# Moving 32 more latent tokens from the gathered expert path to the dense path: the dense width, its job schedule and its memory overlay

A Trainium2 kernel in raw Bass, reviewed for correctness before it was run.

## The reference

~~~python
import jax
import jax.numpy as jnp
from jax import lax
import numpy as np
D_MODEL = 1024
BATCH = 1
SEQ = 128
DEPTH = 2
DEC_BATCH = 1
DEC_SEQ = 512
PAST_LEN = 128
GRID_W = 64
HEAD_DIM = 64
N_HEADS_A = 8
N_KV_HEADS = 2
Q_PER_KV = N_HEADS_A // N_KV_HEADS
N_HEADS_R = 8
D_ATTN = N_HEADS_A * HEAD_DIM
D_KV = N_KV_HEADS * HEAD_DIM
D_RWKV = N_HEADS_R * HEAD_DIM
WINDOW = 128
BLOCK = 128
ROPE_BASE = 10000.0
DECAY_RANK = 64
ICLR_RANK = 64
GATE_RANK = 128
CONV_W = 3
DECAY_SCALE = 0.606531
GN_EPS = 64e-5
N_KEYS = 128
N_EXPERTS = N_KEYS * N_KEYS
PEER_HEADS = 8
PEER_TOPK = 16
D_QUERY = 256
HALF_Q = D_QUERY // 2
PEER_CHUNK = 128
N_MOD = 6
EPS = 1e-6
NEG_INF = -1e30
D_IN = D_ATTN + 2 * D_KV + 3 * D_RWKV + 2 * DECAY_RANK + 2 * ICLR_RANK + GATE_RANK
kernel_name = "hybrid_dit_swa_rwkv7_peer_step"
def _rms(x, g):
    xf = x.astype(jnp.float32)
    y = xf * lax.rsqrt(jnp.mean(xf * xf, axis=-1, keepdims=True) + EPS)
    return (y * g.astype(jnp.float32)).astype(x.dtype)
def _split_proj(z):
    sizes = (D_ATTN, D_KV, D_KV, 3 * D_RWKV, 2 * DECAY_RANK, 2 * ICLR_RANK, GATE_RANK)
    out = []
    o = 0
    for s in sizes:
        out.append(z[..., o:o + s])
        o += s
    return out
def _axial_rope(x):
    T = x.shape[1]
    rows = T // GRID_W
    row = jnp.repeat(jnp.arange(rows), GRID_W).astype(jnp.float32)
    col = jnp.tile(jnp.arange(GRID_W), rows).astype(jnp.float32)
    half = HEAD_DIM // 2
    quarter = half // 2
    freqs = ROPE_BASE ** (-jnp.arange(quarter, dtype=jnp.float32) / quarter)
    def rot(xa, pos):
        ang = pos[:, None] * freqs[None, :]
        cos = jnp.cos(ang)[None, :, None, :]
        sin = jnp.sin(ang)[None, :, None, :]
        x1 = xa[..., :quarter].astype(jnp.float32)
        x2 = xa[..., quarter:].astype(jnp.float32)
        return jnp.concatenate([x1 * cos - x2 * sin, x1 * sin + x2 * cos], axis=-1)
    out = jnp.concatenate([rot(x[..., :half], row), rot(x[..., half:], col)], axis=-1)
    return out.astype(x.dtype)
def _attend(q, k, v, valid, sink):
    s = jnp.einsum('bqgrd,bkgd->bgrqk', q, k).astype(jnp.float32) * (HEAD_DIM ** -0.5)
    if valid is not None:
        s = jnp.where(valid[None, None, None], s, NEG_INF)
    B, G, R, Q = s.shape[:4]
    sk = jnp.broadcast_to(sink.astype(jnp.float32)[None, :, :, None, None], (B, G, R, Q, 1))
    p = jax.nn.softmax(jnp.concatenate([s, sk], axis=-1), axis=-1)[..., :-1]
    return jnp.einsum('bgrqk,bkgd->bqgrd', p.astype(v.dtype), v)
def _context_attention(q, k, v, sink):
    B, S = q.shape[:2]
    nb = S // BLOCK
    qb = jnp.moveaxis(q.reshape(B, nb, BLOCK, N_KV_HEADS, Q_PER_KV, HEAD_DIM), 1, 0)
    out = lax.map(lambda qi: _attend(qi, k, v, None, sink), qb)
    return jnp.moveaxis(out, 0, 1).reshape(B, S, D_ATTN)
def _latent_attention(q, k, v, ck, cv, sink):
    B, T = q.shape[:2]
    P = ck.shape[1]
    nb = T // BLOCK
    pad = ((0, 0), (BLOCK, BLOCK), (0, 0), (0, 0))
    kp = jnp.pad(k, pad)
    vp = jnp.pad(v, pad)
    qb = jnp.moveaxis(q.reshape(B, nb, BLOCK, N_KV_HEADS, Q_PER_KV, HEAD_DIM), 1, 0)
    qoff = jnp.arange(BLOCK)
    koff = jnp.arange(3 * BLOCK) - BLOCK
    ctx_valid = jnp.ones((BLOCK, P), dtype=bool)
    def blk(args):
        qi, i = args
        start = i * BLOCK
        kl = lax.dynamic_slice_in_dim(kp, start, 3 * BLOCK, axis=1)
        vl = lax.dynamic_slice_in_dim(vp, start, 3 * BLOCK, axis=1)
        qpos = start + qoff
        kpos = start + koff
        band = (jnp.abs(qpos[:, None] - kpos[None, :]) <= WINDOW) & (kpos[None, :] >= 0) & (kpos[None, :] < T)
        valid = jnp.concatenate([band, ctx_valid], axis=1)
        return _attend(qi, jnp.concatenate([kl, ck], axis=1), jnp.concatenate([vl, cv], axis=1), valid, sink)
    out = lax.map(blk, (qb, jnp.arange(nb)))
    return jnp.moveaxis(out, 0, 1).reshape(B, T, D_ATTN)
def _centred_conv(x, w):
    T = x.shape[1]
    r = CONV_W // 2
    xp = jnp.pad(x, ((0, 0), (r, r), (0, 0)))
    out = xp[:, 0:T] * w[0]
    for j in range(1, CONV_W):
        out = out + xp[:, j:j + T] * w[j]
    return out
def _rwkv_step(S, inp):
    r, w, kk, a, k, v = inp
    sk = jnp.einsum('bdhvk,bdhk->bdhv', S, kk)
    S = S * w[..., None, :] - sk[..., :, None] * (kk * a)[..., None, :] + v[..., :, None] * k[..., None, :]
    return S, jnp.einsum('bdhvk,bdhk->bdhv', S, r)
def _rwkv(rkv, wd, ad, gd, s0, p):
    B, T, _ = rkv.shape
    rkv = _centred_conv(rkv, p['conv_rkv'])
    r, k, v = rkv[..., :D_RWKV], rkv[..., D_RWKV:2 * D_RWKV], rkv[..., 2 * D_RWKV:]
    wd = wd.reshape(B, T, 2, DECAY_RANK)
    ad = ad.reshape(B, T, 2, ICLR_RANK)
    w = jnp.exp(-DECAY_SCALE * jax.nn.sigmoid(p['w0'] + jnp.einsum('btdr,drc->btdc', jnp.tanh(wd), p['w2'])))
    a = jax.nn.sigmoid(p['a0'] + jnp.einsum('btdr,drc->btdc', ad, p['a2']))
    kk = (k * p['k_k']).reshape(B, T, N_HEADS_R, HEAD_DIM).astype(jnp.float32)
    kk = kk * lax.rsqrt(jnp.sum(kk * kk, axis=-1, keepdims=True) + EPS)
    kmod = k[:, :, None, :] * (1.0 + (a - 1.0) * p['k_a'])
    def per_dir(t):
        return t.reshape(B, T, 2, N_HEADS_R, HEAD_DIM)
    def shared(t):
        return jnp.broadcast_to(t.reshape(B, T, 1, N_HEADS_R, HEAD_DIM), (B, T, 2, N_HEADS_R, HEAD_DIM))
    def to_scan(t):
        t = jnp.stack([t[:, :, 0], jnp.flip(t[:, :, 1], axis=1)], axis=2)
        return jnp.moveaxis(t, 1, 0).astype(jnp.float32)
    xs = (to_scan(shared(r)), to_scan(per_dir(w)), to_scan(shared(kk)),
          to_scan(per_dir(a)), to_scan(per_dir(kmod)), to_scan(shared(v)))
    s_final, y = lax.scan(_rwkv_step, s0.astype(jnp.float32), xs)
    y = jnp.moveaxis(y, 0, 1)
    y = y[:, :, 0] + jnp.flip(y[:, :, 1], axis=1)
    mu = jnp.mean(y, axis=-1, keepdims=True)
    var = jnp.mean(jnp.square(y - mu), axis=-1, keepdims=True)
    yn = ((y - mu) * lax.rsqrt(var + GN_EPS)).reshape(B, T, D_RWKV)
    yn = (yn * p['ln_x_g'].astype(jnp.float32) + p['ln_x_b'].astype(jnp.float32)).astype(rkv.dtype)
    rh = r.reshape(B, T, N_HEADS_R, HEAD_DIM)
    kh = k.reshape(B, T, N_HEADS_R, HEAD_DIM)
    vh = v.reshape(B, T, N_HEADS_R, HEAD_DIM)
    bonus = (jnp.sum(rh * kh * p['r_k'], axis=-1, keepdims=True) * vh).reshape(B, T, D_RWKV)
    gate = jax.nn.sigmoid(gd) @ p['g2']
    return (yn + bonus) * gate, s_final.astype(rkv.dtype)
def _token_mixers(h, p, ck, cv, cstate):
    B, T, _ = h.shape
    q, k, v, rkv, wd, ad, gd = _split_proj(h @ p['w_in'])
    q = _rms(q.reshape(B, T, N_HEADS_A, HEAD_DIM), p['q_norm'])
    k = _rms(k.reshape(B, T, N_KV_HEADS, HEAD_DIM), p['k_norm'])
    v = v.reshape(B, T, N_KV_HEADS, HEAD_DIM)
    sink = p['sink'].reshape(N_KV_HEADS, Q_PER_KV)
    if ck is None:
        attn = _context_attention(q, k, v, sink)
        s0 = jnp.zeros((B, 2, N_HEADS_R, HEAD_DIM, HEAD_DIM), jnp.float32)
    else:
        attn = _latent_attention(_axial_rope(q), _axial_rope(k), v, ck, cv, sink)
        s0 = cstate
    rw, s_final = _rwkv(rkv, wd, ad, gd, s0, p)
    out = jnp.concatenate([attn, rw], axis=-1) @ p['w_out']
    if ck is None:
        return out, (k, v, s_final)
    return out, None
def _peer(h, p):
    B, T, D = h.shape
    n = B * T
    x = h.reshape(n, D)
    q = (x @ p['w_query']).reshape(n, PEER_HEADS, 2, HALF_Q)
    s = jnp.einsum('nhcq,ckq->nhck', q, p['sub_keys']).astype(jnp.float32)
    sv, si = lax.top_k(s, PEER_TOPK)
    cand = (sv[:, :, 0, :, None] + sv[:, :, 1, None, :]).reshape(n, PEER_HEADS, PEER_TOPK * PEER_TOPK)
    cidx = (si[:, :, 0, :, None] * N_KEYS + si[:, :, 1, None, :]).reshape(n, PEER_HEADS, PEER_TOPK * PEER_TOPK)
    top_s, top_j = lax.top_k(cand, PEER_TOPK)
    eidx = jnp.take_along_axis(cidx, top_j, axis=-1)
    g = jax.nn.softmax(top_s, axis=-1).astype(h.dtype)
    nc = n // PEER_CHUNK
    xc = x.reshape(nc, PEER_CHUNK, D)
    ec = eidx.reshape(nc, PEER_CHUNK, PEER_HEADS * PEER_TOPK)
    gc = g.reshape(nc, PEER_CHUNK, PEER_HEADS * PEER_TOPK)
    u_tab = p['expert_u']
    v_tab = p['expert_v']
    def chunk(args):
        xi, ei, gi = args
        act = jax.nn.gelu(jnp.einsum('ced,cd->ce', u_tab[ei], xi))
        return jnp.einsum('ce,ced->cd', gi * act, v_tab[ei])
    y = lax.map(chunk, (xc, ec, gc))
    return y.reshape(B, T, D)
def _layer(x, cond, p, ck, cv, cstate):
    mod = jax.nn.silu(cond) @ p['w_mod'] + p['b_mod']
    sh1, sc1, g1, sh2, sc2, g2 = jnp.split(mod, N_MOD, axis=-1)
    h = _rms(x, p['norm1']) * (1.0 + sc1) + sh1
    out, ctx = _token_mixers(h, p, ck, cv, cstate)
    x = x + g1 * out
    h = _rms(x, p['norm2']) * (1.0 + sc2) + sh2
    x = x + g2 * _peer(h, p)
    return x, ctx
def setup_inputs(seed: int = 0) -> dict:
    key = jax.random.key(seed)
    ks = jax.random.split(key, 40)
    def nrm(k, shape, scale):
        return scale * jax.random.normal(k, shape, jnp.float32)
    centre = jnp.zeros((CONV_W,), jnp.float32).at[CONV_W // 2].set(1.0)
    return {
        'x_prompt': nrm(ks[0], (BATCH, SEQ, D_MODEL), 1.0),
        'x_sample': nrm(ks[1], (DEC_BATCH, DEC_SEQ, D_MODEL), 1.0),
        'cache_k': nrm(ks[2], (DEC_BATCH, DEPTH, PAST_LEN, N_KV_HEADS, HEAD_DIM), 1.0),
        'cache_v': nrm(ks[3], (DEC_BATCH, DEPTH, PAST_LEN, N_KV_HEADS, HEAD_DIM), 1.0),
        'state_rwkv': nrm(ks[4], (DEC_BATCH, DEPTH, 2, N_HEADS_R, HEAD_DIM, HEAD_DIM), 0.3),
        'c': nrm(ks[5], (DEC_BATCH, D_MODEL), 1.0),
        'c_ctx': nrm(ks[6], (D_MODEL,), 1.0),
        'w_mod': nrm(ks[7], (DEPTH, D_MODEL, N_MOD * D_MODEL), 0.5 * D_MODEL ** -0.5),
        'b_mod': nrm(ks[8], (DEPTH, N_MOD * D_MODEL), 0.02),
        'norm1': 1.0 + nrm(ks[9], (DEPTH, D_MODEL), 0.05),
        'norm2': 1.0 + nrm(ks[10], (DEPTH, D_MODEL), 0.05),
        'w_in': nrm(ks[11], (DEPTH, D_MODEL, D_IN), D_MODEL ** -0.5),
        'q_norm': 1.0 + nrm(ks[12], (DEPTH, HEAD_DIM), 0.05),
        'k_norm': 1.0 + nrm(ks[13], (DEPTH, HEAD_DIM), 0.05),
        'sink': nrm(ks[14], (DEPTH, N_HEADS_A), 0.5),
        'conv_rkv': centre[None, :, None] + nrm(ks[15], (DEPTH, CONV_W, 3 * D_RWKV), 0.2),
        'w0': nrm(ks[16], (DEPTH, 2, D_RWKV), 1.0),
        'w2': nrm(ks[17], (DEPTH, 2, DECAY_RANK, D_RWKV), DECAY_RANK ** -0.5),
        'a0': nrm(ks[18], (DEPTH, 2, D_RWKV), 0.5),
        'a2': nrm(ks[19], (DEPTH, 2, ICLR_RANK, D_RWKV), ICLR_RANK ** -0.5),
        'g2': nrm(ks[20], (DEPTH, GATE_RANK, D_RWKV), GATE_RANK ** -0.5),
        'k_k': 0.85 + nrm(ks[21], (DEPTH, D_RWKV), 0.05),
        'k_a': 1.0 + nrm(ks[22], (DEPTH, D_RWKV), 0.05),
        'r_k': nrm(ks[23], (DEPTH, N_HEADS_R, HEAD_DIM), 0.1),
        'ln_x_g': 1.0 + nrm(ks[24], (DEPTH, D_RWKV), 0.05),
        'ln_x_b': nrm(ks[25], (DEPTH, D_RWKV), 0.02),
        'w_out': nrm(ks[26], (DEPTH, D_MODEL, D_MODEL), D_MODEL ** -0.5),
        'w_query': nrm(ks[27], (DEPTH, D_MODEL, PEER_HEADS * D_QUERY), D_MODEL ** -0.5),
        'sub_keys': nrm(ks[28], (DEPTH, 2, N_KEYS, HALF_Q), HALF_Q ** -0.5),
        'expert_u': nrm(ks[29], (DEPTH, N_EXPERTS, D_MODEL), D_MODEL ** -0.5),
        'expert_v': nrm(ks[30], (DEPTH, N_EXPERTS, D_MODEL), PEER_HEADS ** -0.5),
    }
def reference(x_prompt, x_sample, cache_k, cache_v, state_rwkv, c, c_ctx, w_mod, b_mod, norm1, norm2,
              w_in, q_norm, k_norm, sink, conv_rkv, w0, w2, a0, a2, g2, k_k, k_a, r_k, ln_x_g, ln_x_b,
              w_out, w_query, sub_keys, expert_u, expert_v):
    cond_ctx = c_ctx[None, None, :]
    cond_lat = c[:, None, :]
    yp = x_prompt
    ys = x_sample
    ks_out, vs_out, ss_out = [], [], []
    for i in range(DEPTH):
        p = {
            'w_mod': w_mod[i], 'b_mod': b_mod[i], 'norm1': norm1[i], 'norm2': norm2[i],
            'w_in': w_in[i], 'q_norm': q_norm[i], 'k_norm': k_norm[i], 'sink': sink[i],
            'conv_rkv': conv_rkv[i], 'w0': w0[i], 'w2': w2[i], 'a0': a0[i], 'a2': a2[i],
            'g2': g2[i], 'k_k': k_k[i], 'k_a': k_a[i], 'r_k': r_k[i],
            'ln_x_g': ln_x_g[i], 'ln_x_b': ln_x_b[i], 'w_out': w_out[i],
            'w_query': w_query[i], 'sub_keys': sub_keys[i],
            'expert_u': expert_u[i], 'expert_v': expert_v[i],
        }
        yp, ctx = _layer(yp, cond_ctx, p, None, None, None)
        ks_out.append(ctx[0])
        vs_out.append(ctx[1])
        ss_out.append(ctx[2])
        ys, _ = _layer(ys, cond_lat, p, cache_k[:, i], cache_v[:, i], state_rwkv[:, i])
    new_cache_k = jnp.stack(ks_out, axis=1)
    new_cache_v = jnp.stack(vs_out, axis=1)
    new_state_rwkv = jnp.stack(ss_out, axis=1)
    return (yp, ys, new_cache_k, new_cache_v, new_state_rwkv)
_drawn_inputs = setup_inputs
def setup_inputs(seed=0):
    import zlib
    import numpy as np
    out = dict(_drawn_inputs(seed))
    spreads = {}
    factors = {'cache_k': 3.29,
     'cache_v': 2.732,
     'state_rwkv': 8.0,
     'norm2': 2.788,
     'q_norm': 8.0,
     'sink': 64.0,
     'k_k': 4.193,
     'ln_x_g': 5.019,
     'ln_x_b': 8.0}
    for name, (base, spread) in spreads.items():
        noise = np.random.default_rng([zlib.crc32(name.encode()), seed]).standard_normal(out[name].shape)
        drawn = base * np.exp(spread * noise) if base else spread * noise
        out[name] = jnp.asarray(drawn.astype(out[name].dtype))
    for name, factor in factors.items():
        out[name] = (out[name] * factor).astype(out[name].dtype)
    return out
~~~

## The kernel before

This version passed the check below.

Parts that the change does not touch are left out, as marked.

~~~python
from contextlib import ExitStack, contextmanager
import numpy as np
import concourse.bass as bass
from concourse import mybir
F32 = mybir.dt.float32
F32R = mybir.dt.float32r
BF16 = mybir.dt.bfloat16
U32 = mybir.dt.uint32
ALU = mybir.AluOpType
ACT = mybir.ActivationFunctionType
AX = mybir.AxisListType
P = 128
D = 1024
KB = D // P
CTX, LAT = 128, 512
DENSE = 448
T = CTX + LAT
TILES = T // P
LTILES = LAT // P
HALF = T // 2
LAYERS = 2
HD = 64
HEADS = 8
D_R = 512
RB = D_R // P
IN_BLOCKS = 21
Q_BLOCKS = 16
OUT_BLOCKS = 8
W_BLOCKS = IN_BLOCKS + OUT_BLOCKS + Q_BLOCKS
Z_K, Z_V, Z_RKV, Z_WD, Z_AD, Z_GD = 4, 5, 6, 18, 19, 20
N_KEYS = 128
TOPK = 16
EPS = 1e-6
GN_EPS = 64e-5
DECAY = 0.606531
CHUNK = 64
CHUNKS = T // CHUNK
LEVELS = 6
N_MASKS = 5 + LEVELS
MIN_F32 = -3.0e38
FIRST_SEM = 110
SEGMENTS = ((0, 0, CTX), (1, CTX, T))
STAGES = []
_PV = [("norm1", KB), ("norm2", KB), ("q_norm", 1), ("k_norm", 1), ("conv", 36), ("a0", 8),
       ("k_k", 4), ("k_a", 4), ("r_k", 4), ("ln_g", 4), ("ln_b", 4), ("b_mod", 48), ("sink", 8), ("w0", 8)]
PV = {}
# ... lines 47 to 50 left out
NPV = _at
@contextmanager
def stage(nc, *names):
    sems = [nc.alloc_semaphore(n, num=FIRST_SEM + i) for i, n in enumerate(names)]
    STAGES.append(names[0])
    with nc.Block(name="stage_%s_%d" % (names[0], len(STAGES)), no_gpsimd_drain=True) as block:
        yield (block, *sems)
    nc.all_engine_barrier(sems_to_clear=range(FIRST_SEM, FIRST_SEM + len(sems)))
    for sem in sems:
        nc.release_semaphore(sem)
# ... lines 61 to 78 left out
def prologue(nc, s):
    CH = 4
    N = LAYERS * 48 // CH
    W = CH * P
    U = 3
    with ExitStack() as mem:
        cond = mem.enter_context(nc.sbuf_tensor("cond", [P, KB, 2], F32))
        tanh_c = mem.enter_context(nc.sbuf_tensor("tanh_c", [P, KB, 2], F32))
        w = mem.enter_context(nc.sbuf_tensor("mod_w", [P, U, KB, W], F32))
        w_hi = mem.enter_context(nc.sbuf_tensor("mod_w_hi", [P, U, KB, W], F32R))
        w_lo = mem.enter_context(nc.sbuf_tensor("mod_w_lo", [P, U, KB, W], F32R))
        rows = mem.enter_context(nc.sbuf_tensor("mod_rows", [4, U, W], F32))
        ps = mem.enter_context(nc.psum_tensor("mod_ps", [4, U, W], F32))
        ps_t = mem.enter_context(nc.psum_tensor("mod_ps_t", [P, LAYERS * 48 * 4], F32))
        names = ["cond_in", "ident_in", "pv_in", "x_in", "const_in", "w_in0", "w_in1", "w_in2", "tanhed",
                 "silu", "hi", "split", "done", "rows_ready", "turned", "chain"]
        with stage(nc, *["p_" + n for n in names]) as (block, *sems):
# ... lines 96 to 98 left out
            def _(sp):
# ... lines 100 to 106 left out
                for n in range(U, N):
                    sp.wait_ge(e["split"], n - U + 1)
                    load(n)
                    if n == 8:
                        sp.dma_start(s.pv[:], s.d["pv"][0]).then_inc(e["pv_in"], 16)
                        for dst, src in ((s.ones, s.d["ones"]), (s.blk, s.d["blk"])):
                            sp.dma_start(dst[:], src).then_inc(e["const_in"], 16)
                sp.dma_start(s.x[:], s.d["x_in"]).then_inc(e["x_in"], 16)
                sp.wait_ge(e["const_in"], 32)
# ... lines 116 to 196 left out
def rms_modulate(nc, s, name, gain, shift, hi, lo):
    with ExitStack() as mem:
        h = mem.enter_context(nc.sbuf_tensor(name + "_h" + s.run, [P, 3, T], F32))
        total = mem.enter_context(nc.sbuf_tensor(name + "_total" + s.run, [P, T], F32))
        r = mem.enter_context(nc.sbuf_tensor(name + "_r" + s.run, [P, TILES], F32))
        sums = mem.enter_context(nc.psum_tensor(name + "_sums" + s.run, [P, 512], F32))
        wide = mem.enter_context(nc.psum_tensor(name + "_wide" + s.run, [P, 2, 512], F32))
        spare = mem.enter_context(nc.psum_tensor(name + "_spare" + s.run, [P, 512], F32))
# ... lines 205 to 275 left out
def mixer_input(nc, s, layer, hi, lo, cum):
    order = [Z_AD, Z_WD] + [Z_RKV + 4 + b for b in range(4)] + [Z_RKV + 8 + b for b in range(4)] + \
            [Z_RKV + b for b in range(4)] + [Z_K, 0, 1, 2, 3, Z_V, Z_GD]
    N, BEHIND = len(order), 3
    FIRST = {name: order.index(n) for name, n in (("k", Z_RKV + 4), ("v", Z_RKV + 8), ("r", Z_RKV), ("qk", Z_K))}
# ... lines 281 to 292 left out
    with ExitStack() as mem:
        def sb(name, shape, dt=F32):
            return mem.enter_context(nc.sbuf_tensor("mi_" + name + s.run, shape, dt))
# ... lines 296 to 305 left out
        ps = mem.enter_context(nc.psum_tensor("mi_ps" + s.run, [P, 2, 2, 512], F32))
        side = mem.enter_context(nc.psum_tensor("mi_side" + s.run, [P, 2, 2, 512], F32))
# ... lines 308 to 680 left out
def attention(nc, s, layer):
    with ExitStack() as mem:
        def sb(name, shape):
            return mem.enter_context(nc.sbuf_tensor("at_" + name + s.run, shape, F32))
# ... lines 685 to 693 left out
        with mem.enter_context(ExitStack()) as inner:
            ps = inner.enter_context(nc.psum_tensor("rope_ps" + s.run, [P, 5, LAT], F32))
            ps_v = inner.enter_context(nc.psum_tensor("rope_psv" + s.run, [P, 2, 4 * P], F32))
            with stage(nc, "rope_loaded", "rope_kv_out", "rope_rotated", "rope_v_ready", "rope_cos",
# ... lines 698 to 700 left out
                def _(sp):
                    for dst, src in ((rope, s.d["rope"]), (swap, s.d["swap"]),
                                     (ck, s.d["cache_k"][bass.ds(layer, 1)].rearrange("a p n -> p (a n)")),
                                     (cv, s.d["cache_v"][bass.ds(layer, 1)].rearrange("a p n -> p (a n)"))):
                        sp.dma_start(dst[:], src).then_inc(loaded, 16)
                    sp.dma_start(mask[:], s.d["masks"].rearrange("m p n -> p m n")).then_inc(mask_in, 16)
                    sp.dma_start(s.d["kv_out"][bass.ds(layer, 1)].rearrange("a p b n -> p (a b) n"),
# ... lines 708 to 764 left out
        SLOTS, PART = 3, HEADS // 2
        N = 2 * TILES
# ... lines 767 to 769 left out
        ps_s = mem.enter_context(nc.psum_tensor("at_ps_s" + s.run, [P, 4, 4 * P], F32))
        ps_t = mem.enter_context(nc.psum_tensor("at_ps_t" + s.run, [P, 2, 4 * P], F32))
        ps_o = mem.enter_context(nc.psum_tensor("at_ps_o" + s.run, [P, 2, 4, P], F32))
        with stage(nc, "at_scores", "at_masked", "at_negated", "at_top", "at_exp", "at_den", "at_inverse",
                   "at_probs", "at_pt_ready", "at_pt_taken", "at_out", "at_out_taken") as \
                (block, scores, masked, negated, top_ready, exped, den_ready, inverse, probs, pt_ready, pt_taken,
                 out_ready, out_taken):
            def half(n):
                return slice((n % 2) * HD, (n % 2) * HD + HD)
            def tile(part):
# ... lines 780 to 901 left out
def rwkv_stream(nc, s, w, d):
# ... lines 903 to 916 left out
    W = home["W"].rearrange("p (n b t) -> p n b t", n=3, t=P)
# ... lines 918 to 936 left out
def rwkv_scan(nc, s, w, layer):
# ... lines 938 to 943 left out
    with stage(nc, *["r%d_%s" % (d, n) for d in range(2) for n in names]) as (block, *sems):
# ... lines 945 to 957 left out
        def first_state(st, i):
            return st.init if i == 1 - st.d else st.state[0]
        def by_head(st, bank, half):
            return st.ps[:, bank:bank + 2, 256 * half:256 * half + 256].rearrange("p h (b t) -> p h b t", b=RB)
        def pairs(ap):
            return ap.rearrange("p (h b) t -> p h b t", h=2)
        @block.scalar
        def _(act):
            def decays(st, i):
# ... lines 967 to 971 left out
                for dst, at, sign in ((st.W_ex, outer, -DECAY), (st.W_inv, inner, DECAY), (st.W_in, inner, -DECAY)):
                    nc.scalar.activation(dst.rearrange("p b (c t) -> p b c t", c=2), st.cum[:, :, c:c + 2, at:at + CHUNK],
                                         ACT.Exp, scale=sign).then_inc(e["w_ready"], 1)
            def tokens(st, i, n, dst, sign):
                act.wait_ge(st.e["tr_done"], 3 * i + n)
                for q in range(2):
# ... lines 978 to 1005 left out
        def _(pool):
            def rk(st, i, n):
# ... lines 1008 to 1014 left out
                dst, a, b = ((st.kT, st.W_inv, st.kmod), (st.rT, st.W_in, s.rkv[:, 0:4, :]))[n]
                nc.gpsimd.tensor_tensor(dst, a, b[:, :, token(st, i)], ALU.mult).then_inc(e["rk_ready"], 1)
            for n in range(2):
                for st in streams:
# ... lines 1019 to 1028 left out
        def _(dve):
            v = nc.vector
            def ab(st, i):
# ... lines 1032 to 1037 left out
                v.tensor_tensor(st.bT, st.W_inv, st.kka[:, :, token(st, i)], ALU.mult).then_inc(e["ab_ready"], 1)
            def cut(dst, src, mask, done):
                v.tensor_tensor(pairs(dst), src, mask, ALU.mult).then_inc(done, 1)
            def corner(st, i, lv):
                dve.wait_ge(st.e["q_done"], LEVELS * i + lv)
# ... lines 1043 to 1126 left out
        def _(pe):
            mm, tr = nc.tensor.matmul, nc.tensor.transpose
            def rows(n):
                return slice(CHUNK * n, CHUNK * n + CHUNK)
            def pair_product(st, bank, half, left, right):
                for b in range(RB):
                    for h, c in quads:
# ... lines 1134 to 1152 left out
            def twin_product(st, left, right):
# ... lines 1154 to 1156 left out
                return last
            def to_tokens(st, src):
                for b in range(RB):
                    last = tr(st.ps[:, 2 + b // 2, 256 + b % 2 * P:256 + b % 2 * P + P], src[:, b, :], s.ident[:])
# ... lines 1161 to 1259 left out
def rwkv(nc, s, layer, cum):
    with ExitStack() as work:
        def wb(name, *shape):
            return work.enter_context(nc.sbuf_tensor("rw_" + name + s.run, [P, *shape], F32))
# ... lines 1264 to 1282 left out
        w.ps = work.enter_context(nc.psum_tensor("rw_ps" + s.run, [P, 8, 512], F32))
        with stage(nc, "rw_loaded") as (block, loaded):
            @block.sync
            def _(sp):
                for dst, src in ((w.masks, s.d["r_masks"]), (w.ident2, s.d["ident2"])):
                    sp.dma_start(dst[:], src).then_inc(loaded, 16)
                sp.wait_ge(loaded, 32)
        rwkv_scan(nc, s, w, layer)
def finish_mixer(nc, s, layer, hi, lo):
# ... lines 1292 to 1294 left out
    U = 4
    def column(name, n):
        return s.pvs(name)[:, n:n + 1]
    def halves(ap):
        return ap.rearrange("p (q n) -> p q n", q=2)
    def half(ap, q):
        return ap[:, q * HALF:(q + 1) * HALF]
    with ExitStack() as mem:
        raw = mem.enter_context(nc.sbuf_tensor("fm_raw" + s.run, [P, U, KB, P], F32))
        w_hi = mem.enter_context(nc.sbuf_tensor("fm_w_hi" + s.run, [P, U, KB, P], F32R))
        w_lo = mem.enter_context(nc.sbuf_tensor("fm_w_lo" + s.run, [P, U, KB, P], F32R))
        sel = mem.enter_context(nc.sbuf_tensor("fm_sel" + s.run, [P, 52], F32))
        ps = mem.enter_context(nc.psum_tensor("fm_ps" + s.run, [P, 2, 2, 512], F32))
        side = mem.enter_context(nc.psum_tensor("fm_side" + s.run, [P, 2, 2, 512], F32))
# ... lines 1309 to 1312 left out
        with stage(nc, *["fm_" + n for n in names]) as (block, *sems):
# ... lines 1314 to 1335 left out
            def _(pe):
                mm = nc.tensor.matmul
                def mean(b):
# ... lines 1339 to 1342 left out
                    last.then_inc(e["mean"], 1)
                def gate(b):
                    if b == 0:
                        pe.wait_ge(e["g2_in"], 16)
# ... lines 1347 to 1351 left out
                    for q in range(2):
                        last = mm(gate_ps[b % 2][:, q, 0:HALF], g2[:, b * P:(b + 1) * P], half(gd, q), start=True, stop=True)
                    last.then_inc(e["gate"], 1)
                def sums():
                    pe.wait_ge(e["sel_in"], 32)
# ... lines 1357 to 1362 left out
                def widen(b):
# ... lines 1364 to 1367 left out
                    for q in range(2):
                        pe.wait_ge(e["root"], q + 1)
                        mm(side[:, b % 2, q, 0:HALF], wide[0:8, b * P:(b + 1) * P], half(root, q), start=True,
                           stop=True).then_inc(e["wide"], 1)
                def project_block(n, blocks):
# ... lines 1373 to 1393 left out
                for b in range(RB):
                    mean(b)
                gate(0)
                sums()
                gate(1)
                gate(2)
                gate(3)
                project_block(0, range(0, 4))
                widen(0)
# ... lines 1403 to 1412 left out
            def _(act):
# ... lines 1414 to 1421 left out
                def take_gate(b):
                    act.wait_ge(e["gate"], b + 1)
                    nc.scalar.activation(halves(gate_g[:, b, :]), gate_ps[b % 2][:, :, 0:HALF], ACT.Copy,
                                         scale=column("ln_g", b)).then_inc(e["gate_g"], 1)
# ... lines 1426 to 1435 left out
                for q in range(2):
                    act.wait_ge(e["ms"], q + 1)
                    nc.scalar.activation(half(root, q), half(root, q), ACT.Sqrt).then_inc(e["sqrt"], 1)
                take_gate(1)
                take_gate(2)
# ... lines 1441 to 1468 left out
            def _(dve):
# ... lines 1470 to 1484 left out
                def gated_bonus(b):
                    dve.wait_ge(e["gate"], b + 1)
                    dve.wait_ge(e["gate_g"], b + 1)
                    dve.wait_ge(e["bonus_in"], 16)
# ... lines 1489 to 1492 left out
                for q in range(2):
                    v.tensor_scalar(half(root, q), ps[0:8, 0, q, 0:HALF], 1.0 / HD, GN_EPS, ALU.mult,
                                    ALU.add).then_inc(e["ms"], 1)
                gated_bonus(1)
                for q in range(2):
                    dve.wait_ge(e["sqrt"], q + 1)
                    v.reciprocal(half(root, q), half(root, q)).then_inc(e["root"], 1)
                gated_bonus(2)
                gated_bonus(3)
                for b in range(RB):
                    dve.wait_ge(e["scaled"], b + 1)
                    for q in range(2):
                        dve.wait_ge(e["wide"], 2 * b + q + 1)
                        v.tensor_tensor(half(product[:, b, :], q), half(scaled[:, b, :], q), side[:, b % 2, q, 0:HALF],
                                        ALU.mult).then_inc(e["normed"], 1)
                    if b >= 1:
# ... lines 1509 to 1520 left out
def query_scores(nc, s, layer, hi, lo, best, best_f, u_raw, banks):
    U, N = 2, Q_BLOCKS
    with ExitStack() as mem:
        def sb(name, shape, dt=F32):
            return mem.enter_context(nc.sbuf_tensor("qry_" + name + s.run, shape, dt))
# ... lines 1526 to 1532 left out
        s.x_away, s.u_first = (nc.alloc_semaphore(n, num=FIRST_SEM - 2 + k) for k, n in enumerate(("x_away", "u_first")))
# ... lines 1534 to 1640 left out
def experts(nc, s, layer, norm, query):
    H, K = HEADS, TOPK
    SLOTS = H * K
    B, S, N = 4, 2, 16
    QUADS = N // B
    LEAD, ROWS = 20, 3
    CHUNKS = P // N
    TURN = ROWS * CHUNKS
    X = LAT - DENSE
    BLOCK, G = P // 4, 3
    FIRST_CHUNKS = CHUNKS - X // N
    ALL_CHUNKS = DENSE // N
    ALL_GROUPS = DENSE // B
    HALF_GROUPS = BLOCK // B
    HALVES = DENSE // BLOCK
    TAIL = LEAD + ALL_CHUNKS * ROWS
    PIECE = 32
    PIECES = P // PIECE
    R, A = 4, 4
    U, AHEAD = 7, 4
    JOBS = SLOTS + X * SLOTS // P
    X_JOBS = JOBS - SLOTS
    CTX_JOBS = range(X_JOBS // 2, X_JOBS // 2 + SLOTS)
    modulate_next = layer + 1 < LAYERS
    POOL_LOW = (1, 3)
    OWN_LOW = tuple(r for r in range(R) if r not in POOL_LOW)
    EARLY_DOTS = 6
    bounds = [EARLY_DOTS]
    for c in range(ALL_CHUNKS):
        bounds.append(bounds[-1] + (3 if c < FIRST_CHUNKS else 5 + c % 2))
    dots_of = [range(bounds[c], bounds[c + 1]) for c in range(ALL_CHUNKS)]
    LAST_DOTS = 6
    late_dots = range(bounds[-1], JOBS)
    TURN_AT, WEIGHTS_AT = 13, (9, 18)
    def tile_of(c):
        return LTILES if c < FIRST_CHUNKS else 1 + (c - FIRST_CHUNKS) // CHUNKS
    def column_of(c):
        return c * N if c < FIRST_CHUNKS else (c - FIRST_CHUNKS) % CHUNKS * N
    def token_of(c):
        return DENSE - FIRST_CHUNKS * N + c * N if c < FIRST_CHUNKS else (c - FIRST_CHUNKS) * N
    def sums_of(r):
        return range((r - 2) * 3 // 2, (r - 1) * 3 // 2) if r >= 2 else range(0)
    room = s.x[:].rearrange("p b t -> p (b t)")
    whole = ExitStack()
    with ExitStack() as mem:
        def sb(name, shape, dt=F32):
            return mem.enter_context(nc.sbuf_tensor("tk_" + name + s.run, shape, dt))
        hi, lo = sb("h2_hi", [P, KB, T], F32R), sb("h2_lo", [P, KB, T], F32R)
        norm(hi, lo)
        u_raw = sb("u_raw", [P, 3, KB, P])
        u_hi, u_lo = sb("u_hi", [P, 2, KB, P], F32R), sb("u_lo", [P, 2, KB, P], F32R)
        act_e = sb("act_e", [P, 2, DENSE])
        picked, gate, dots = sb("picked", [P, JOBS], U32), sb("gate", [P, JOBS]), sb("dots", [P, JOBS])
        fetched, h_x = sb("fetched", [P, U - 1, D]), sb("h_x", [P, D])
        shape = [P, TILES, 2 * HEADS, TOPK]
        best, best_f = sb("best", shape), sb("best_f", shape, BF16)
        ps = whole.enter_context(nc.psum_tensor("ex_ps" + s.run, [P, 8, 512], F32))
        query(hi, lo, best, best_f, u_raw, ps)
        one_hot = sb("one_hot", [P, 2, 2, QUADS, P, B], BF16)
        iota_b, ranks_b = sb("iota_b", [P, P, B], BF16), sb("ranks_b", [P, K], BF16)
        top, top_i = sb("top", [P, H, K]), sb("top_i", [P, H, K], U32)
        slot = sb("slot", [P, 2, H, K], BF16)
        ghk = sb("ghk", [P, 3, SLOTS])
        den, idle = sb("den", [P, H]), sb("idle", [P, 1])
        num_hk, g_hk = sb("num_hk", [P, 2, P], BF16), sb("g_hk", [P, DENSE])
        grid = sb("grid", [P, G, P, BLOCK])
    cand = room[:, 0:H * K * K].rearrange("p (h a) -> p h a", h=H)
    hot = room[:, 0:H * K * K // 2].bitcast(BF16).rearrange("p (h a b) -> p h a b", h=H, a=K)
    slot_i = room[:, 1024:1280].bitcast(U32).rearrange("p (c h k) -> p c h k", c=2, h=H)
    on_j = room[:, 2048:3072].rearrange("p (u t n) -> p u t n", u=S, t=B)
    on_i = room[:, 3072:4096].rearrange("p (u t n) -> p u t n", u=S, t=B)
    iota = room[:, 2048:2176]
    sc = room[:, 4096:4736].rearrange("p (m n) -> p m n", m=TILES)
    val = room[:, 4736:4816].rearrange("p (m n) -> p m n", m=TILES)
    idx = room[:, 4816:4896].bitcast(U32).rearrange("p (m n) -> p m n", m=TILES)
    number = room[:, 1280:1408]
    number_i = room[:, 1408:1536].bitcast(U32)
    rows = [fetched[:, k] for k in range(U - 1)] + [room[:, 4096:5120]]
    with ExitStack() as mem:
        def sb(name, shape, dt=F32):
            return mem.enter_context(nc.sbuf_tensor("ex_" + name + s.run, shape, dt))
        sum_c, sum_x = sb("sum_c", [P, D]), sb("sum_x", [P, D])
        a1 = sb("a1", [P, A, DENSE])
        sb("spare", [P, 6400])
        g1 = sb("g1", [P, HALVES, A, BLOCK])
        sb("apart", [P, 6272])
        sb("kept", [P, 3 * JOBS + U * D])
        v_raw, a0, g0 = sb("v_raw", [P, R, D]), sb("a0", [P, A, DENSE]), sb("g0", [P, HALVES, A, BLOCK])
        wa = sb("wa", [P, 2, DENSE])
        v_hi, v_lo = sb("v_hi", [P, R, D], F32R), sb("v_lo", [P, R, D], F32R)
        wa_hi, wa_lo = sb("wa_hi", [P, R, DENSE], F32R), sb("wa_lo", [P, R, DENSE], F32R)
    a, g_in = (a0, a1), (g0, g1)
    with ExitStack() as mem:
        ps_a = ps[:, 0:2, 0:DENSE]
        ps_hx = ps[:, 4:6, :].rearrange("p q n -> p (q n)")
        ps_h = ps[:, 2:4, :].rearrange("p q n -> p (q n)")
        ps_g = ps[:, 4:6, :].rearrange("p u (n t) -> p u n t", t=B)
        ps_t = ps[:, 6, 0:3 * P].rearrange("p (k n) -> p k n", k=3)
        score_ps = ps[:, 4:8, :].rearrange("p (c b) (m n) -> p c (b m) n", c=2, n=N_KEYS)
        ps_c = ps[:, 0:2, :].rearrange("p q (b n) -> p (q b) n", n=P)
        ps_x = ps[:, 2, :].rearrange("p (b n) -> p b n", n=X)
        names = ["u_in0", "u_in1", "u_in2", "u_hi", "u_split", "a_done", "gelu", "a_out0", "a_out1", "iota_in", "pv_in",
                 "chain", "late", "exp_in", "exped", "chosen", "turned", "copied", "hot", "spread", "grid_ps", "taken",
                 "stored0", "stored1", "stored2", "h_tok", "hx_tok", "hx_in", "picked", "row0", "row1", "row2", "row3", "row4", "row5", "row6", "dotted", "dots_gelu", "gated",
                 "summed", "x_in0", "x_in1", "v_in0", "v_in1", "v_in2", "v_in3", "ag_in0", "ag_in1", "v_hi", "v_split", "v_low",
                 "wa", "wa_hi", "wa_split", "y_done", "y_last", "y_used", "turned_c"]
        with stage(nc, *["ex_" + n for n in names]) as (block, *sems):
# ... lines 1748 to 1755 left out
            def _(sp):
# ... lines 1757 to 1764 left out
                def put(q, i):
                    sp.wait_ge(e["taken"], S + (q + 1) * HALF_GROUPS)
                    sp.dma_start(s.d["grid"][i * PIECE // A:(i + 1) * PIECE // A, :, (q - FIRST_CHUNKS * N // BLOCK) % HALVES].rearrange("g j r t -> j g (r t)"),
                                 grid[:, q % G, i * PIECE:(i + 1) * PIECE].rearrange("p (g r) t -> p g (r t)", r=A)
                                 ).then_inc(stored[q % G], 16)
# ... lines 1770 to 1821 left out
            def _(pe):
                def row(base, at, blocks):
# ... lines 1824 to 1828 left out
                    for kb in blocks:
                        last = matmul_latent(nc, ps_a[:, k], u_hi[:, k, kb], u_lo[:, k, kb], hi[:, kb, CTX:CTX + DENSE], lo[:, kb, CTX:CTX + DENSE],
                                             kb == 0, kb == KB - 1)
                    if blocks[-1] == KB - 1:
# ... lines 1833 to 1840 left out
                def turn(n):
                    pe.wait_ge(e["chosen"], n)
                    for n in range(3):
                        last = nc.tensor.transpose(ps_t[:, n, :], ghk[:, n, :], s.ident[:])
                    last.then_inc(e["turned"], 1)
                def chunk(base, groups, c):
# ... lines 1847 to 1857 left out
                def second(turn, r, blocks):
# ... lines 1859 to 1863 left out
                    for b in blocks:
# ... lines 1865 to 1868 left out
                        if first and b == 0:
                            pe.wait_ge(e["gelu"], N_KEYS)
                        c = slice(b * P, (b + 1) * P)
                        last = matmul_latent(nc, ps[:, b, 0:DENSE], v_hi[:, k, c], v_lo[:, k, c], wa_hi[:, k], wa_lo[:, k], first, final)
                        if final:
                            last.then_inc(e["y_last"], 1)
# ... lines 1875 to 1892 left out
                pe.wait_ge(e["hx_in"], 1)
                for c in range(FIRST_CHUNKS):
                    if c == 1:
                        turn(2)
                    chunk(0, 0, c)
                with pe.Fori(0, LTILES - 2) as m:
                    for c in range(CHUNKS):
                        if c == CHUNKS - 1:
                            turn(m + 3)
                        chunk(m * TURN, m * (P // B), FIRST_CHUNKS + c)
                for c in range(ALL_CHUNKS - CHUNKS, ALL_CHUNKS):
                    chunk(0, 0, c)
# ... lines 1905 to 1927 left out
            def _(act):
# ... lines 1929 to 1944 left out
                def weights(m):
                    act.wait_ge(e["exp_in"], m + 1)
                    nc.scalar.activation(ghk[:, 2, :], ghk[:, 2, :], ACT.Exp).then_inc(e["exped"], 1)
                def widen(n):
                    c, q, u = n // QUADS, n % QUADS, n % S
# ... lines 1950 to 1990 left out
                for c in range(ALL_CHUNKS):
                    r, n = LEAD + c * ROWS, c * QUADS
                    widen(n + 1)
                    if c == 2:
                        weights(2)
                    if c >= FIRST_CHUNKS and column_of(c) == 5 * N and tile_of(c) < LTILES - 1:
                        weights(2 + tile_of(c))
                    take(n)
# ... lines 1999 to 2030 left out
            def _(pool):
# ... lines 2032 to 2036 left out
                def fetch(n):
                    k, of = n % U, n % JOBS
                    if n == CTX_JOBS.start:
                        pool.wait_ge(e["picked"], 2)
                    if n >= JOBS + U:
                        pool.wait_ge(e["summed"], n - U - JOBS + 1)
                    elif n >= U:
                        pool.wait_ge(e["dotted"], n - U + 1)
                    nc.gpsimd.indirect_dma_start(rows[k], None, s.d["rows_u" if n < JOBS else "expert_rows"],
                                                 bass.IndirectOffsetOnAxis(ap=picked[:, of:of + 1], axis=0)).then_inc(row_in[k], 16)
                def low_v(r):
                    pool.wait_ge(e["v_hi"], r + 1)
                    nc.gpsimd.tensor_tensor(v_lo[:, r % R], v_raw[:, r % R], v_hi[:, r % R].bitcast(F32),
                                            ALU.subtract).then_inc(e["v_low"], 1)
                for r in range(LEAD + 2):
                    low(r)
                    if r == TURN_AT + 2:
                        pool.wait_ge(e["picked"], 1)
                        for n in range(AHEAD):
                            fetch(n)
                    if r > TURN_AT + 2 and r - TURN_AT - 3 < EARLY_DOTS:
                        fetch(r - TURN_AT - 3 + AHEAD)
                for n in range(LEAD - TURN_AT - 1, EARLY_DOTS):
                    fetch(n + AHEAD)
                for c in range(ALL_CHUNKS):
# ... lines 2062 to 2086 left out
            def _(dve):
# ... lines 2088 to 2092 left out
                def search(m, place):
                    g = ghk[:, 2, :].rearrange("p (h k) -> p h k", k=K)
                    pairs = best[:, m].rearrange("p (h c) k -> p h c k", c=2)
                    pairs_f = best_f[:, m].rearrange("p (h c) k -> p h c k", c=2)
# ... lines 2097 to 2121 left out
                    def numbers(c):
                        link(v.tensor_tensor(hot, bcast(slot[:, c], 3, K), bcast(bcast(ranks_b[:], 1, K), 1, H), ALU.is_equal))
                        link(v.tensor_tensor(hot, hot, bcast(pairs_f[:, :, c, :], 2, K), ALU.mult))
                        link(v.tensor_reduce(ghk[:, c, :].rearrange("p (h k) -> p h k", k=K), hot, AX.X, ALU.add))
                    def shares():
                        dve.wait_ge(e["exped"], place + 1)
# ... lines 2128 to 2132 left out
                    def keep():
                        dve.wait_ge(e["turned"], 1 if place == 0 else max(place, 2))
                        v.tensor_copy(num_hk[:], ps_t[:, 0:2])
                        n = DENSE - (m - 1) * P if m == LTILES else P
                        link(v.tensor_copy(g_hk[:, (m - 1) * P:(m - 1) * P + n], ps_t[:, 2, 0:n]))
                    def count():
                        link(v.tensor_scalar(number, ghk[:, 0], float(P), float(layer * N_KEYS * P), ALU.mult, ALU.add))
                    def pick():
                        shares()
                        v.tensor_tensor(gate[:, CTX_JOBS.start:CTX_JOBS.stop].rearrange("p (h k) -> p h k", k=K), g,
                                        bcast(den[:], 2, K), ALU.mult)
                        count()
                        ins = v.tensor_tensor(picked[:, CTX_JOBS.start:CTX_JOBS.stop], number, ghk[:, 1], ALU.add)
                        ins.then_inc(e["picked"], 1)
                        dve.wait_ge(e["picked"], 2)
                    def pick_x():
                        count()
                        link(v.tensor_tensor(number_i, number, ghk[:, 1], ALU.add))
                        dve.wait_ge(e["chosen"], 1)
                        half = X_JOBS // 2
                        for k in range(2):
                            to = slice(CTX_JOBS.stop * k, CTX_JOBS.stop * k + half)
                            for src, dst, at in ((P - X, 0, 0), (P - X // 2, X // 2, 0), (P - X, P - X, X_JOBS),
                                                 (P - X // 2, P - X // 2, X_JOBS)):
                                cols, n = slice(at + k * half, at + k * half + half), X // 2
                                v.tensor_copy(gate[dst:dst + n, to], ghk[src:src + n, 2, cols])
                                last = v.tensor_copy(picked[dst:dst + n, to], number_i[src:src + n, cols])
                        last.then_inc(e["picked"], 1)
                        dve.wait_ge(e["picked"], 1)
                    first = [lambda: (candidates(), top16((0, 1))), lambda: top16((2, 3)), lambda: top16((4, 5)),
                             lambda: (top16((6, 7)), ranks()), lambda: numbers(0), lambda: numbers(1)]
                    return first + ([pick] if m == 0 else [normalise, pick_x, keep] if m == LTILES else [normalise, keep])
                def one_hots(c):
                    if c >= 2:
                        dve.wait_ge(e["spread"], (c - 1) * QUADS)
                    at = column_of(c)
                    for n in range(2):
                        last = v.tensor_tensor(one_hot[:, c % 2, n], bcast(iota_b[:], 1, QUADS),
                                               bcast(num_hk[:, n, at:at + N].rearrange("p (q t) -> p q t", t=B), 2, P), ALU.is_equal)
                    last.then_inc(e["hot"], 1)
                def dot(n):
                    row, h = rows[n % U], ps_h if n in CTX_JOBS else h_x[:]
                    dve.wait_ge(row_in[n % U], n // U * 16 + 16)
                    if n == 0:
                        dve.wait_ge(e["hx_in"], 1)
                    if n == CTX_JOBS.start:
                        dve.wait_ge(e["h_tok"], 1)
                    v.tensor_tensor_reduce(row, row, h, 1.0, 0.0, ALU.mult, ALU.add, dots[:, n:n + 1]).then_inc(e["dotted"], 1)
# ... lines 2181 to 2216 left out
                for u in range(2):
                    late(v.tensor_copy(sc, score_ps[:, u, 0:TILES, :]))
                    late(best_keys(nc, settle_late, sc, val, idx, best, best_f, slice(2 * H - 2 + u, 2 * H - 1 + u)))
                for part in search(LTILES, 0):
                    part()
                one_hots(0)
                first_tile, context = search(1, 1), search(0, 2)
                for n, part in enumerate(first_tile[:-1]):
                    part()
                    if n < EARLY_DOTS:
                        dot(n)
                for c in range(ALL_CHUNKS):
# ... lines 2229 to 2231 left out
                    if m == LTILES:
                        for part in context[2 * c:2 * c + 2]:
                            part()
                        if c == FIRST_CHUNKS - 1:
                            dve.wait_ge(e["hot"], c + 1)
                            first_tile[-1]()
# ... lines 2238 to 2248 left out
                LAG = 2
# ... lines 2250 to 2261 left out
                for r in range(LAG, N_KEYS):
                    prepare(r)
                    if r == LAG:
                        dve.wait_ge(e["dots_gelu"], 1)
                        v.tensor_tensor(dots[:], dots[:], gate[:], ALU.mult).then_inc(e["gated"], 1)
                        dve.wait_ge(e["gated"], 1)
                        dve.wait_ge(e["a_done"], N_KEYS)
# ... lines 2269 to 2276 left out
                for b in range(KB):
                    if b == 6:
                        dve.wait_ge(e["x_in1"], 16)
                    dve.wait_ge(e["y_last"], b + 1)
                    latent = s.x[:, b, CTX:CTX + DENSE]
                    last = v.scalar_tensor_tensor(latent, ps[:, b, 0:DENSE], s.mod[:, 5 * KB + b, 1:2], latent, ALU.mult, ALU.add)
                    if b < 3:
                        last.then_inc(e["y_used"], 1)
# ... lines 2285 to 2293 left out
    for sem in (s.x_away, s.u_first):
        nc.release_semaphore(sem)
    whole.close()
def build(nc, d):
    STAGES.clear()
    with ExitStack() as mem:
        def sb(name, *shape):
            return mem.enter_context(nc.sbuf_tensor(name, [P, *shape], F32))
# ... lines 2302 to 2305 left out
        s.silu_parts = mem.enter_context(nc.sbuf_tensor("silu_parts", [P, KB, 4], F32R))
# ... lines 2307 to 2311 left out
        for layer in range(LAYERS):
            s.run = str(layer)
            with ExitStack() as mixers:
                s.z = mixers.enter_context(nc.sbuf_tensor("z" + s.run, [P, IN_BLOCKS, T], F32))
                s.mix = mixers.enter_context(nc.sbuf_tensor("mix" + s.run, [P, KB, T], F32))
                s.v_tok = s.z[:, Z_RKV:Z_RKV + 4, :].rearrange("p b t -> p (b t)").rearrange("p (m n) -> p m n", n=D_R)
                s.rkv = mixers.enter_context(nc.sbuf_tensor("rk" + s.run, [P, KB, T], F32))
                with nc.sbuf_tensor("cum" + s.run, [P, KB, CHUNKS, CHUNK + 1], F32) as cum:
                    with nc.sbuf_tensor("h1_hi" + s.run, [P, KB, T], F32R) as hi, nc.sbuf_tensor("h1_lo" + s.run, [P, KB, T], F32R) as lo:
# ... lines 2321 to 2323 left out
                with nc.sbuf_tensor("m_hi" + s.run, [P, KB, T], F32R) as hi, nc.sbuf_tensor("m_lo" + s.run, [P, KB, T], F32R) as lo:
                    finish_mixer(nc, s, layer, hi, lo)
            experts(nc, s, layer, lambda hi, lo: rms_modulate(nc, s, "n2", s.gain2, 3 * KB, hi, lo),
                    lambda *to: query_scores(nc, s, layer, *to))
            if layer + 1 < LAYERS:
                next_modulation(nc, s)
# ... lines 2330 to 2361 left out
def rwkv_constants():
# ... lines 2363 to 2377 left out
    return np.tile(masks.transpose(2, 0, 1, 3), (2, 1, 1, 1)), np.tile(np.eye(CHUNK, dtype=np.float32), (2, 1))
def layout(x):
# ... lines 2380 to 2396 left out
    o["pv"] = np.concatenate([
        feat(x["norm1"]), feat(x["norm2"]), np.tile(x["q_norm"], (1, 2))[:, :, None],
        np.tile(x["k_norm"], (1, 2))[:, :, None], conv, feat(x["a0"].reshape(LAYERS, -1)), feat(x["k_k"]),
# ... lines 2400 to 2424 left out
    o["iota"] = np.tile(np.arange(P, dtype=np.float32), (P, 1))
    return {k: np.ascontiguousarray(v, dtype=v.dtype) for k, v in o.items()}
OUTS = {"x_out": (P, KB, T), "kv_out": (LAYERS, P, 2, CTX), "state_out": (LAYERS * 2, P, 256)}
def kernel(**inputs):
# ... lines 2429 to 2432 left out
    dram = {name: nc.dram_tensor("in_" + name, a.shape, mybir.dt.from_np(a.dtype), kind="ExternalInput").ap()
            for name, a in arrays.items()}
    for name, shape in OUTS.items():
        dram[name] = nc.dram_tensor("out_" + name, shape, F32, kind="ExternalOutput").ap()
    dram["grid"] = nc.dram_tensor("grid_scratch", (N_KEYS // 4, P, DENSE // 32, 4, 32), F32, kind="Internal").ap()
    dram["act_spill"] = nc.dram_tensor("act_spill", (N_KEYS // 4, P, 4, DENSE), F32, kind="Internal").ap()
    dram["x_spill"] = nc.dram_tensor("x_spill", (P, KB, T), F32, kind="Internal").ap()
    dram["bonus_spill"] = nc.dram_tensor("bonus_spill", (P, RB, T), F32, kind="Internal").ap()
# ... lines 2441 to 2450 left out
~~~

## The change

The expert stage handles `DENSE` latent tokens with dense matmuls over all keys, and the remaining `X` latent tokens, together with the context tile, by gathering expert rows. Raising `DENSE` from 448 to 480 leaves 32 gathered latent tokens and cuts the row jobs from 192 to 160, so DVE and Pool do less gather work while the dense side gains two chunks. The dot and sum schedules are re-spaced for 160 jobs. The overlay padding becomes a formula in `DENSE`, and `pick_x` deals each remaining token's 128 slots over four partition groups instead of two.

~~~diff
--- before.py
+++ after.py
@@ -12,9 +12,9 @@
 P = 128
 D = 1024
 KB = D // P
 CTX, LAT = 128, 512
-DENSE = 448
+DENSE = 480
 T = CTX + LAT
 TILES = T // P
 LTILES = LAT // P
 HALF = T // 2
@@ -1663,12 +1663,12 @@
     CTX_JOBS = range(X_JOBS // 2, X_JOBS // 2 + SLOTS)
     modulate_next = layer + 1 < LAYERS
     POOL_LOW = (1, 3)
     OWN_LOW = tuple(r for r in range(R) if r not in POOL_LOW)
-    EARLY_DOTS = 6
+    EARLY_DOTS = 2
     bounds = [EARLY_DOTS]
     for c in range(ALL_CHUNKS):
-        bounds.append(bounds[-1] + (3 if c < FIRST_CHUNKS else 5 + c % 2))
+        bounds.append(bounds[-1] + (1 if c < 4 else 5))
     dots_of = [range(bounds[c], bounds[c + 1]) for c in range(ALL_CHUNKS)]
     LAST_DOTS = 6
     late_dots = range(bounds[-1], JOBS)
     TURN_AT, WEIGHTS_AT = 13, (9, 18)
@@ -1678,9 +1678,9 @@
         return c * N if c < FIRST_CHUNKS else (c - FIRST_CHUNKS) % CHUNKS * N
     def token_of(c):
         return DENSE - FIRST_CHUNKS * N + c * N if c < FIRST_CHUNKS else (c - FIRST_CHUNKS) * N
     def sums_of(r):
-        return range((r - 2) * 3 // 2, (r - 1) * 3 // 2) if r >= 2 else range(0)
+        return range((r - 2) * 5 // 4, (r - 1) * 5 // 4) if r >= 2 else range(0)
     room = s.x[:].rearrange("p b t -> p (b t)")
     whole = ExitStack()
     with ExitStack() as mem:
         def sb(name, shape, dt=F32):
@@ -1722,9 +1722,9 @@
         sum_c, sum_x = sb("sum_c", [P, D]), sb("sum_x", [P, D])
         a1 = sb("a1", [P, A, DENSE])
         sb("spare", [P, 6400])
         g1 = sb("g1", [P, HALVES, A, BLOCK])
-        sb("apart", [P, 6272])
+        sb("apart", [P, (69632 + 8 * DENSE - 33792 - 32 * DENSE) // 4])
         sb("kept", [P, 3 * JOBS + U * D])
         v_raw, a0, g0 = sb("v_raw", [P, R, D]), sb("a0", [P, A, DENSE]), sb("g0", [P, HALVES, A, BLOCK])
         wa = sb("wa", [P, 2, DENSE])
         v_hi, v_lo = sb("v_hi", [P, R, D], F32R), sb("v_lo", [P, R, D], F32R)
@@ -2151,13 +2151,12 @@
                         dve.wait_ge(e["chosen"], 1)
                         half = X_JOBS // 2
                         for k in range(2):
                             to = slice(CTX_JOBS.stop * k, CTX_JOBS.stop * k + half)
-                            for src, dst, at in ((P - X, 0, 0), (P - X // 2, X // 2, 0), (P - X, P - X, X_JOBS),
-                                                 (P - X // 2, P - X // 2, X_JOBS)):
-                                cols, n = slice(at + k * half, at + k * half + half), X // 2
-                                v.tensor_copy(gate[dst:dst + n, to], ghk[src:src + n, 2, cols])
-                                last = v.tensor_copy(picked[dst:dst + n, to], number_i[src:src + n, cols])
+                            for q in range(P // X):
+                                dst, cols = slice(q * X, q * X + X), slice(q * X_JOBS + k * half, q * X_JOBS + k * half + half)
+                                v.tensor_copy(gate[dst, to], ghk[P - X:P, 2, cols])
+                                last = v.tensor_copy(picked[dst, to], number_i[P - X:P, cols])
                         last.then_inc(e["picked"], 1)
                         dve.wait_ge(e["picked"], 1)
                     first = [lambda: (candidates(), top16((0, 1))), lambda: top16((2, 3)), lambda: top16((4, 5)),
                              lambda: (top16((6, 7)), ranks()), lambda: numbers(0), lambda: numbers(1)]
~~~

## The check

The check is the build for the chip, then a run in the instruction-level simulator with its race detector on. The run must end, and the outputs must be finite and agree with the reference within bounds. The ways it can end:

A. it passes
B. a data race: two accesses to the same memory (SBUF, PSUM or DRAM) that nothing orders, a PSUM bank conflict among them
C. a semaphore race: a wait that different increments can meet, or an increment or clear that is not ordered with a wait and can change what the wait sees
D. deadlock or hang: instructions wait on each other for ever, whether the build finds the cycle, the simulator stops, or the run times out
E. NaN or inf turns up in an output or on the way
F. wrong values: finite, but they differ from the reference by more than the check allows
G. a read of memory that was never written or still holds another tile's data, or an access out of bounds
H. the build refuses the kernel: no space, an operand or instruction that the hardware rules do not allow, or a check of the builder such as low-precision accumulation
I. the chip stops the program with an error

## The review, before the run

**Derived constants.**
- `X`=32, `FIRST_CHUNKS`=6, `ALL_CHUNKS`=30, `ALL_GROUPS`=120, `HALVES`=15, `TAIL`=110, `JOBS`=160, `X_JOBS`=32, `CTX_JOBS`=16..143.
- `TAIL` moves by 6 (104 to 110), and so does the first row of the looped tiles (32 to 38). The phases of the three raw slots and the two split slots are therefore kept.
- The PE loop covers 6 + 16 + 8 = 30 chunks.

**Overlay.**
- `picked` starts at 69632 + 8·480 = 73472. In the second layout, `sum_c`, `sum_x`, `a1`, `spare` and `g1` end at 33792 + 32·480 = 49152. `apart` adds 24320 bytes, giving 73472, so `kept` lands exactly on `picked`.
- `kept` is 3·160 + 7·1024 words, the size of `picked`, `gate`, `dots`, `fetched` and `h_x`.
- `g1` now spans 41472..49152, still inside `u_raw` slots 0 and 1.
- `a0` spans 120448..128128 and ends where `one_hot` ends.
- `g0` overlaps the first 1056 bytes of grid slot 0, against 160 before. It is filled from all stored halves, so its load already depends on the stores.
- `v_hi` row 2 now also touches grid slot 1. That is safe if all stores are awaited before the second pass; those waits are not shown.

**Space.** The second layout grows from 185600 to 187776 bytes per partition. The Trainium skill's SBUF page leaves about 208 KiB (212992 bytes) usable. The outer tensors (`s.x` at 20480, plus parameters, identity and modulation) look like 23 to 25 KB. It should fit, but narrowly.

**PSUM.** `ps[:, b, 0:DENSE]` uses 1920 bytes of a 2048-byte bank. `ps_x` becomes 16 blocks of 32 columns, which is harmless if it is indexed by `b`.

**`pick_x`.**
- Source partitions 96..127 are the tokens from 480 up. Group `q` writes partitions 32q..32q+31 with slots 32q + 16k for 16 columns.
- The targets are columns 0..15 and 144..159; the context fills 16..143. Every column on every partition is written.
- All starts are multiples of 32, and there are still 16 copies before the one increment of `picked`.

**Fetches and dots.**
- Pool fetches 0..3 at r=15, then 4 and 5. `range(6, 2)` is empty, and chunk 0 continues with 6.
- The bounds run from 2, through 6 after chunk 3, to 136. That leaves 24 late dots for 18 tail rows plus `LAST_DOTS`=6. Before, 42 = 24·1.5 + 6.
- `context[2*c:2*c+2]` still runs `pick` at chunk 3; later slices are empty. Fetch 16 is issued ahead of dot 12 in chunk 5, after `picked` can reach 2. Dot 16 runs in chunk 6, the chunk that held the first context dot before.
- With seven rows, fetch n waits for `dotted` n−6. With a lead of four, that dot needs only rows already fetched, so no cycle forms.

**Sums.** `sums_of` reaches 157 at r=127 and 160 at r=129. The old form reached 189 and 192. Both leave three for the end.

**Grid.** `(q - FIRST_CHUNKS * N // BLOCK) % HALVES` is (q−3)%15, so q=0 goes to half 12, which is token 384. This agrees with `token_of(0)`. Each store semaphore now covers five halves. `keep` copies 96 columns for the last tile.

**Searches.** `first_tile[-1]()` moves to chunk 5. `turn(2)` stays at PE chunk 1, so `ps_t` holds tile 1 until it is copied. The ACT `weights(2 + tile_of(c))` calls follow `tile_of` and `column_of`.

**Numerics.** More tokens use the same high/low split matmuls, so no new error source appears.

**Least trusted.** The unseen code that fills `h_x` (token p % 32 on every partition) and folds `sum_x` back over partition groups. If either assumes two groups, partitions go unwritten or partial sums are lost. The old `pick_x` was written for two groups, which makes this a real doubt. The neighbouring expressions use `X` and `P`, and the other constants tied to 448 were revisited, so a general form is more likely.

A 0.64, B 0.06, C 0.02, D 0.04, E 0.01, F 0.09, G 0.06, H 0.07, I 0.01

Forecast: A.

## The result

The version passed the check.

## An earlier try

An earlier version of this change deadlocked:

~~~text
DeadlockException: Deadlock detected!
simulate(): machine quiescent with 6 timeline(s) still parked — deadlock:
  core 0 I-10153: parked on SemWait { wait: SyncWait { sync_type: semaphore, id: 114, ant_name: Some("ex_u_split"), wait_mode: sem_ge_imm, wait_value: Some(30), wait_reg: None }, receive_overhead_ns: 0 }
  core 0 I-11932: parked on SemWait { wait: SyncWait { sync_type: semaphore, id: 114, ant_name: Some("ex_u_split"), wait_mode: sem_ge_imm, wait_value: Some(30), wait_reg: None }, receive_overhead_ns: 12 }
  core 0 I-15163: parked on SemWait { wait: SyncWait { sync_type: semaphore, id: 130, ant_name: Some("ex_grid_ps"), wait_mode: sem_ge_imm, wait_value: Some(13), wait_reg: None }, receive_overhead_ns: 8 }
  core 0 I-15165: parked on DeviceAcquire { device: Engine { engine: Activation, component: WAIT_STAGE }, role: OTHER, parts: DeviceParts { mask: 65535, mode: 0 } }
  core 0 I-17609: parked on SemWait { wait: SyncWait { sync_type: semaphore, id: 138, ant_name: Some("ex_picked"), wait_mode: sem_ge_imm, wait_value: Some(2), wait_reg: None }, receive_overhead_ns: 8 }
[cut]
~~~

From that version to this one:

~~~diff
--- before.py
+++ after.py
@@ -1658,22 +1658,22 @@
     PIECES = P // PIECE
     R, A = 4, 4
     U, AHEAD = 7, 4
     JOBS = SLOTS + X * SLOTS // P
     X_JOBS = JOBS - SLOTS
     CTX_JOBS = range(X_JOBS // 2, X_JOBS // 2 + SLOTS)
     modulate_next = layer + 1 < LAYERS
     POOL_LOW = (1, 3)
     OWN_LOW = tuple(r for r in range(R) if r not in POOL_LOW)
-    EARLY_DOTS = 6
+    EARLY_DOTS = 2
     bounds = [EARLY_DOTS]
     for c in range(ALL_CHUNKS):
-        bounds.append(bounds[-1] + (3 if c < FIRST_CHUNKS else 4 + c % 2))
+        bounds.append(bounds[-1] + (1 if c < 4 else 5))
     dots_of = [range(bounds[c], bounds[c + 1]) for c in range(ALL_CHUNKS)]
     LAST_DOTS = 6
     late_dots = range(bounds[-1], JOBS)
     TURN_AT, WEIGHTS_AT = 13, (9, 18)
     def tile_of(c):
         return LTILES if c < FIRST_CHUNKS else 1 + (c - FIRST_CHUNKS) // CHUNKS
     def column_of(c):
         return c * N if c < FIRST_CHUNKS else (c - FIRST_CHUNKS) % CHUNKS * N
     def token_of(c):
~~~

## Which parts matter

Each of these was run through the same check:

- the change without its part at lines 16 to 16 (from `DENSE = 448`) of the kernel before: passed the check
- the change without its part at lines 1667 to 1670 (from `EARLY_DOTS = 6`) of the kernel before: deadlocked ("DeadlockException: Deadlock detected! / simulate(): machine quiescent with 6 timeline(s) still parked — deadlock: /   core 0 I-10153: parked on SemWait { wait: SyncWait { sync_type: semaphore, id: 114, ant_name: Some("ex_u_split"), wait_mode: sem_ge_imm, wait_value: Some(30), wait_reg: None }, receive_overhead_ns: 0 }")
- the change without its part at lines 1682 to 1682 (from `return range((r - 2) * 3 // 2, (r - 1) * 3 // 2) if r >= 2 else range(`) of the kernel before: was refused by the build ("IndexError: slice (Some(160), Some(161), None) for dimension 1 is out of range [0, 160] for [128, 160] /   line 2325, in build: experts(nc, s, layer, lambda hi, lo: rms_modulate(nc, s, "n2", s.gain2, 3 * KB, hi, lo), /   line 2086, in experts: @block.vector")

## Why

**Context fetch against the context search.** At `DENSE`=480, `X_JOBS` is 32 and `CTX_JOBS` starts at 16 instead of 32. `fetch(16)` on Pool runs `pool.wait_ge(e["picked"], 2)`. The second increment of `picked` is in `pick` on DVE. `pick` is the seventh entry of `context`, so `context[2 * c:2 * c + 2]` reaches it at chunk 3.

With `(1 if c < 4 else 5)` and two early dots, the bounds are 2, 3, 4, 5, 6, 11, 16, 21. Dot 12 lies in chunk 5 and dot 16 in chunk 6. If Pool's chunk loop keeps the lead of `AHEAD`, as the shown `fetch(n + AHEAD)` lines do, fetch 16 is issued in chunk 5. Both come after chunk 3.

**The slip that breaks it.** The earlier try kept six early dots and three dots per first chunk. Its bounds are 6, 9, 12, 15, 18, so dot 12 is in chunk 2 and dot 16 in chunk 3. With the same lead, Pool then stops at fetch 16 in chunk 2, ahead of its later work. DVE raises `picked` only in chunk 3.

The log agrees: one instruction is parked on `ex_picked` at 2. Two are parked on `ex_u_split` at 30 and one on `ex_grid_ps` at 13, as expected if Pool's remaining splits sit behind that fetch.

The final change without its schedule lines gives the same bounds through chunk 3. It deadlocks with the same first parked instruction. Two runs therefore show that the schedule is needed.

**What closed the cycle** is not shown. A Pool wait in chunk 2 is harmless if DVE can still reach `pick`. One candidate is `dot(16)` standing ahead of `pick` in DVE's chunk 3: it needs row 16, which Pool has not fetched. The other is a DVE wait that leads back to Pool through ACT and PE. The lines that place the dots in the chunk are left out, and so is the sixth parked instruction. Changing only `EARLY_DOTS` to 2, or only the step to `(1 if c < 4 else 5)`, was not run.

**Sum schedule.** `sums_of` now advances 5/4 of a job per row and ends at 157 for r=127, inside 160. The old 3/2 reaches a range starting at 160 for r=109. The run without this line was refused by the build at exactly slice 160 to 161 of `[128, 160]`.

**`pick_x`.** For each `q`, partitions 32q to 32q+31 take slots `q * X_JOBS + k * half` from source partitions 96 to 127. Two pieces of 16 columns on four groups give 4·32 = 128 slots per token. They fill columns 0..15 and 144..159, and `pick` fills 16..143. All 16 copies precede the single `last.then_inc(e["picked"], 1)`. Each entry of the old list copied `X // 2` rows, and its four entries together dealt all `X` tokens over two groups. Keeping it at `X`=32 was not run.

**Overlay.** `apart` evaluates to 6080 words at 480, which places `kept` at byte 73472, where `picked` starts. At 448 it gives the old 6272. The run with everything except `DENSE = 480` passed. At 448 the new loop, formula and schedules therefore pass the check too.

**PSUM.** An output of 480 fp32 takes 1920 bytes of a 2048-byte bank. The Trainium skill's PSUM page allows one bank per matmul output.

**Not settled.** The filling of `h_x`, the folding of `sum_x` and the waits on the grid stores are in lines left out. The pass covers them without saying how they hold. No timing is shown.

## On a chip

Nothing above ran on a chip, so agreement of the outputs there and any gain in time are open. By the Trainium skill's VectorE page, the modelled Vector hang needs an instruction with two SBUF tensor inputs in different quadrants; the new `pick_x` copies have one input each, so by that model they do not start such a hang.

## The review in hindsight

The forecast was right. The step that decided it was the count under "Fetches and dots": "Fetch 16 is issued ahead of dot 12 in chunk 5, after `picked` can reach 2. Dot 16 runs in chunk 6". The runs confirm that the change needs the new spacing, as it needs the new `sums_of`.

Two points were left thin, though neither step was wrong. The review closed deadlock with "With seven rows, fetch n waits for `dotted` n−6 ... so no cycle forms". That argument covers only the reuse of rows. The wait on `picked`, counted in the item before, is the one that parked in the earlier try.

It also never ran the same count on the old schedule. That count would have put dot 16 in chunk 3 beside `pick`, and raised the doubt that the new spacing is required for correctness.

"Least trusted" went to the layout of `h_x` and `sum_x`, a fair doubt about unseen lines; the runs show that the schedule lines were a place where wrong values deadlock. The check of `sums_of` against 160 was right, and the build's refusal of the old formula supports it. The overlay arithmetic also holds, and the new formula returns the old 6272 at 448.

## What to carry to other kernels

When a size constant changes, recount every schedule that was tuned to it. Find the first job that needs a late-produced index, the trip in which it is issued on one engine, and the trip in which the index is produced on the other. An in-order engine that waits early for one job also withholds everything behind that job, so a gather wait can appear as a stalled matmul pipeline. Check the last value of each rate formula against the new count as well: here the old rate ran past 160 columns and the build refused it.
